# V projection of the attention layer: paired high/low weight products in full PSUM banks, with corrections scaled on the Scalar engine

A Trainium2 kernel in raw Bass, reviewed for correctness before it was run.

## The reference

~~~python
import jax, jax.numpy as jnp
from jax import lax
import numpy as np
D_MODEL = 1024
BATCH = 1
SEQ = 256
DEPTH = 2
N_MIXERS = 2
N_HEADS = 16
HEAD_DIM = D_MODEL // N_HEADS
MOBA_BLOCK = 256
MOBA_TOPK = 3
Q_CHUNK = 128
POOL_WINDOWS = (2, 4, 8, 16)
N_POOL_GROUPS = len(POOL_WINDOWS)
POOL_GROUP_DIM = D_MODEL // N_POOL_GROUPS
D_FF = ((8 * D_MODEL // 3 + 127) // 128) * 128
N_ATTN_LAYERS = (DEPTH + N_MIXERS - 1) // N_MIXERS
N_POOL_LAYERS = DEPTH // N_MIXERS
EPS = 1e-6
NEG = -1e30
kernel_name = "hybrid_moba_pool_macaron"
def rmsnorm(x, g):
    xf = x.astype(jnp.float32)
    y = xf * lax.rsqrt(jnp.mean(xf * xf, axis=-1, keepdims=True) + EPS)
    return (y * g.astype(jnp.float32)).astype(x.dtype)
def swiglu(h, w_gate, w_up, w_down):
    return (jax.nn.silu(h @ w_gate) * (h @ w_up)) @ w_down
def alibi_slopes(n_heads):
    return jnp.exp2(-8.0 * jnp.arange(1, n_heads + 1, dtype=jnp.float32) / n_heads)
def moba_attention(h, w_qkv, w_o):
    B, S, D = h.shape
    H, dh, BS = N_HEADS, HEAD_DIM, MOBA_BLOCK
    qkv = h @ w_qkv
    q, k, v = jnp.split(qkv, 3, axis=-1)
    q = q.reshape(B, S, H, dh).astype(jnp.float32) * (dh ** -0.5)
    k = k.reshape(B, S, H, dh).astype(jnp.float32)
    v = v.reshape(B, S, H, dh).astype(jnp.float32)
    nb = -(-S // BS)
    pad = nb * BS - S
    k_pad = jnp.pad(k, ((0, 0), (0, pad), (0, 0), (0, 0)))
    v_pad = jnp.pad(v, ((0, 0), (0, pad), (0, 0), (0, 0)))
    k_blk = k_pad.reshape(B, nb, BS, H, dh).transpose(0, 3, 1, 2, 4)
    v_blk = v_pad.reshape(B, nb, BS, H, dh).transpose(0, 3, 1, 2, 4)
    k_mean = jnp.mean(k_blk, axis=3)
    slopes = alibi_slopes(H)
    n_sel = min(MOBA_TOPK, nb)
    b_ix = jnp.arange(B)[:, None, None, None]
    h_ix = jnp.arange(H)[None, None, :, None]
    def chunk(ci):
        t0 = ci * Q_CHUNK
        qc = lax.dynamic_slice_in_dim(q, t0, Q_CHUNK, axis=1)
        tpos = t0 + jnp.arange(Q_CHUNK, dtype=jnp.int32)
        j = t0 // BS
        gate = jnp.einsum('bchd,bhnd->bchn', qc, k_mean)
        gate = jnp.where(jnp.arange(nb) < j, gate, NEG)
        _, sel = lax.top_k(gate, n_sel)
        valid = jnp.arange(n_sel) < j
        kg = k_blk[b_ix, h_ix, sel]
        vg = v_blk[b_ix, h_ix, sel]
        kpos_sel = sel[..., None] * BS + jnp.arange(BS, dtype=jnp.int32)
        dist_sel = (tpos[None, :, None, None, None] - kpos_sel).astype(jnp.float32)
        s_sel = jnp.einsum('bchd,bchksd->bchks', qc, kg)
        s_sel = s_sel - slopes[None, None, :, None, None] * dist_sel
        s_sel = jnp.where(valid[None, None, None, :, None], s_sel, NEG)
        k_own = lax.dynamic_slice_in_dim(k_pad, j * BS, BS, axis=1)
        v_own = lax.dynamic_slice_in_dim(v_pad, j * BS, BS, axis=1)
        kpos_own = j * BS + jnp.arange(BS, dtype=jnp.int32)
        dist_own = tpos[:, None] - kpos_own[None, :]
        s_own = jnp.einsum('bchd,bshd->bchs', qc, k_own)
        s_own = s_own - slopes[None, None, :, None] * dist_own.astype(jnp.float32)[None, :, None, :]
        s_own = jnp.where((dist_own >= 0)[None, :, None, :], s_own, NEG)
        scores = jnp.concatenate([s_sel.reshape(B, Q_CHUNK, H, n_sel * BS), s_own], axis=-1)
        p = jax.nn.softmax(scores, axis=-1)
        p_sel = p[..., :n_sel * BS].reshape(B, Q_CHUNK, H, n_sel, BS)
        o = (jnp.einsum('bchks,bchksd->bchd', p_sel, vg)
             + jnp.einsum('bchs,bshd->bchd', p[..., n_sel * BS:], v_own))
        return o
    outs = lax.map(chunk, jnp.arange(S // Q_CHUNK, dtype=jnp.int32))
    o = outs.transpose(1, 0, 2, 3, 4).reshape(B, S, D).astype(h.dtype)
    return o @ w_o
def pool_mixer(h, w_pool, scale):
    B, S, D = h.shape
    G = POOL_GROUP_DIM
    hf = h.astype(jnp.float32)
    csum = jnp.concatenate([jnp.zeros((B, 1, D), jnp.float32), lax.cumsum(hf, axis=1)], axis=1)
    t = jnp.arange(S, dtype=jnp.int32)
    groups = []
    for g, w in enumerate(POOL_WINDOWS):
        c = csum[:, :, g * G:(g + 1) * G]
        lo = jnp.maximum(t + 1 - w, 0)
        win_sum = c[:, 1:] - c[:, lo]
        cnt = jnp.minimum(t + 1, w).astype(jnp.float32)
        groups.append(win_sum / cnt[None, :, None] - hf[:, :, g * G:(g + 1) * G])
    y = jnp.stack(groups, axis=2).astype(h.dtype)
    y = jnp.einsum('bsgc,gce->bsge', y, w_pool).reshape(B, S, D)
    return y * scale
def setup_inputs(seed: int = 0) -> dict:
    key = jax.random.key(seed)
    ks = jax.random.split(key, 11)
    f32 = jnp.float32
    x = jax.random.normal(ks[0], (BATCH, SEQ, D_MODEL), f32)
    ln_gains = 1.0 + 0.02 * jax.random.normal(ks[1], (DEPTH, 3, D_MODEL), f32)
    ffn_w_gate = jax.random.normal(ks[2], (DEPTH, 2, D_MODEL, D_FF), f32) * D_MODEL ** -0.5
    ffn_w_up = jax.random.normal(ks[3], (DEPTH, 2, D_MODEL, D_FF), f32) * D_MODEL ** -0.5
    ffn_w_down = jax.random.normal(ks[4], (DEPTH, 2, D_FF, D_MODEL), f32) * D_FF ** -0.5
    attn_w_qkv = jax.random.normal(ks[5], (N_ATTN_LAYERS, D_MODEL, 3 * D_MODEL), f32) * D_MODEL ** -0.5
    attn_w_o = jax.random.normal(ks[6], (N_ATTN_LAYERS, D_MODEL, D_MODEL), f32) * D_MODEL ** -0.5
    pool_w = jax.random.normal(ks[7], (N_POOL_LAYERS, N_POOL_GROUPS, POOL_GROUP_DIM, POOL_GROUP_DIM), f32) * POOL_GROUP_DIM ** -0.5
    pool_scale = 1.0 + 0.1 * jax.random.normal(ks[8], (N_POOL_LAYERS, D_MODEL), f32)
    final_gain = 1.0 + 0.02 * jax.random.normal(ks[9], (D_MODEL,), f32)
    return {"x": x, "ln_gains": ln_gains, "ffn_w_gate": ffn_w_gate, "ffn_w_up": ffn_w_up,
            "ffn_w_down": ffn_w_down, "attn_w_qkv": attn_w_qkv, "attn_w_o": attn_w_o,
            "pool_w": pool_w, "pool_scale": pool_scale, "final_gain": final_gain}
def reference(x, ln_gains, ffn_w_gate, ffn_w_up, ffn_w_down, attn_w_qkv, attn_w_o, pool_w, pool_scale, final_gain):
    for i in range(DEPTH):
        h = rmsnorm(x, ln_gains[i, 0])
        x = x + 0.5 * swiglu(h, ffn_w_gate[i, 0], ffn_w_up[i, 0], ffn_w_down[i, 0])
        h = rmsnorm(x, ln_gains[i, 1])
        m = i // N_MIXERS
        if i % N_MIXERS == 0:
            x = x + moba_attention(h, attn_w_qkv[m], attn_w_o[m])
        else:
            x = x + pool_mixer(h, pool_w[m], pool_scale[m])
        h = rmsnorm(x, ln_gains[i, 2])
        x = x + 0.5 * swiglu(h, ffn_w_gate[i, 1], ffn_w_up[i, 1], ffn_w_down[i, 1])
    return rmsnorm(x, final_gain)
_drawn_inputs = setup_inputs
def setup_inputs(seed=0):
    import zlib
    import numpy as np
    out = dict(_drawn_inputs(seed))
    spreads = {}
    factors = {}
    for name, (base, spread) in spreads.items():
        noise = np.random.default_rng([zlib.crc32(name.encode()), seed]).standard_normal(out[name].shape)
        drawn = base * np.exp(spread * noise) if base else spread * noise
        out[name] = __import__('jax').numpy.asarray(drawn.astype(out[name].dtype))
    for name, factor in factors.items():
        out[name] = (out[name] * factor).astype(out[name].dtype)
    return out
~~~

## The kernel before

This version passed the check below.

Parts that the change does not touch are left out, as marked.

~~~python
from contextlib import ExitStack
import concourse.bass as bass
from concourse import mybir
def build_trunk(nc, x_in, ln_gains, w_gate, w_up, w_down, w_qkv, w_o, pool_w, pool_scale, final_gain, out):
    f32 = mybir.dt.float32
    f32r = mybir.dt.float32r
    ALU = mybir.AluOpType
    ACT = mybir.ActivationFunctionType
    AX = mybir.AxisListType
    P = 128
    SEQ, D = x_in.shape[1], x_in.shape[2]
    F = w_gate.shape[3]
    DC = D // P
    FC = F // P
    TT = SEQ // P
    DB = DC // 2
    GW = 256
    GM = GW // P
    GROUPS = F // GW
    HD = 64
    HEADS = D // HD
    QH = GW // HD
    QUADS = HEADS // QH
    WINDOWS = (2, 4, 8, 16)
    NPG = len(WINDOWS)
    EPS = 1e-6
    NEG = -1e30
    ROWS = DC * GW
    RAW = 3
    FIRST = 3
    STEPS = ((0,), (1,), (2, 3), (4, 5), (6, 7))
    PAIRS = ((0, 1), (2, 3), (4, 5), (6, 7))
    SPL = 4
    EARLY = 6
    DOWN_CHUNKS = [min(DC, FC - c) for c in range(0, FC, DC)]
    OW = 512
    TK = ROWS // OW
    TOKEN_CHUNKS = [min(TK, FC - c) for c in range(0, FC, TK)]
    assert F % GW == 0 and SEQ == 2 * P and GM * D == ROWS and D == 2 * OW
    GU_TILES = 2 * GROUPS
    DOWN_TILES = DB * len(DOWN_CHUNKS)
    assert DOWN_TILES == 2 * len(TOKEN_CHUNKS)
    FFN_TILES = GU_TILES + DOWN_TILES
    ATT_TILES = 4 * QUADS
    COUNTS = 3 + 3 * NPG
    CONSTS = COUNTS + 1 + 5 + NPG * 3 * TT
# ... lines 47 to 50 left out
    TILES = FFN3 + FFN_TILES
    FFN_BASE = (FFN0, FFN1, FFN2, FFN3)
    FFN_NORM = (0, 2, 3, 5)
    NEXT_NORM = (1, 3, 4)
    FOLDS = (0, 1, 2, 3, 4, 5)
    FIRST_HALF = (0, 0, 1, 0)
    def gu_half(f, j):
        return 4 * ((j + FIRST_HALF[f]) % 2)
    def down_bank(f, d):
        return (gu_half(f, GROUPS) + d) % 8
    def first_pieces(n):
        return STEPS if n == 0 else PAIRS
    def step_of(k):
        return [s for s, ks in enumerate(STEPS) if k in ks][0]
    def step_tiles(s):
        return [(n, s if n == 0 else s - 1) for n in range(FIRST) if n == 0 or s]
    def stats_bank(norm):
        return {0: 7, 1: 4, 2: 7, 3: 3, 4: 4, 5: 7}[norm]
    ctx = ExitStack()
    with ctx:
        def sb(name, shape, dt=f32):
            return ctx.enter_context(nc.sbuf_tensor(name, shape, dt))
        def sem(name):
            return ctx.enter_context(nc.semaphore(name))
        raw = sb("raw", [P, RAW, ROWS])
        w_hi = sb("w_hi", [P, SPL, ROWS], f32r)
        w_lo = sb("w_lo", [P, SPL, ROWS], f32r)
        x = sb("x", [P, DC, SEQ])
        xg = sb("xg", [P, DC, 2, SEQ], f32r)
        xg_hi, xg_lo = xg[:, :, 0, :], xg[:, :, 1, :]
        h_all = sb("h_all", [P, FC, 2, SEQ], f32r)
        o_hi, o_lo = h_all[:, 0:DC, 0, :], h_all[:, 0:DC, 1, :]
        NORM_ROWS = 6 * DC
        gains_rows = sb("gains_rows", [NORM_ROWS, P])
        late_rows = sb("late_rows", [DC, P])
        gains = sb("gains", [P, 64])
        ident = sb("ident", [P, P])
        ones = sb("ones", [P, P])
        table = sb("table", [P, 2])
        sq_sum = sb("sq_sum", [P, SEQ])
        mean = sb("mean", [P, SEQ + TT])
        rms_sq = sb("rms_sq", [P, SEQ + TT])
        rstd = sb("rstd", [P, SEQ + TT])
        rstd_t = rstd[:, 0:SEQ]
        rstd_p = rstd[:, SEQ:SEQ + TT]
        half_rstd = sb("half_rstd", [P, SEQ])
        scratch = sb("scratch", [P, 4, GM * SEQ])
        g_sb, s_sb, u_sb, h_sb = [scratch[:, c, :].rearrange("p (m t) -> p m t", m=GM) for c in range(4)]
        q_sb, k_sb = [scratch[:, 2 * c:2 * c + 2, :].rearrange("p b (m t) -> p b m t", m=GM) for c in range(2)]
        pool_u = scratch[:, :, :].rearrange("p g (t e) -> p g t e", t=TT)
        v_sb = sb("v_sb", [P, 2, TT, GW])
        SC = 3 * P
# ... lines 103 to 117 left out
        psum = ctx.enter_context(nc.psum_tensor("psum", [P, 8, 2 * SEQ], f32))
# ... lines 119 to 131 left out
        ACT_COLS = 3 * P
# ... lines 133 to 166 left out
        h_lo_done = sem("h_lo_done")
        y_done = sem("y_done")
        y_sum = sem("y_sum")
        x_T = sem("x_T")
        wo_pair = sem("wo_pair")
        pool_pair = sem("pool_pair")
        pooled = sem("pooled")
        pool_product = sem("pool_product")
        x_done = sem("x_done")
        xg_hi_done = sem("xg_hi_done")
        xg_lo_done = sem("xg_lo_done")
        sq_done = sem("sq_done")
        sq_added = sem("sq_added")
        sq_sum_done = sem("sq_sum_done")
        stats_done = sem("stats_done")
        inv_mean_done = sem("inv_mean_done")
        root_done = sem("root_done")
        newton = sem("newton")
        rstd_done = sem("rstd_done")
        half_rstd_done = sem("half_rstd_done")
        gains_T = sem("gains_T")
        gains_done = sem("gains_done")
        qkv_scaled = sem("qkv_scaled")
        first_v = sem("first_v")
        qk_corr = sem("qk_corr")
        qk_sum = sem("qk_sum")
        score_done = sem("score_done")
        score_biased = sem("score_biased")
        max_done = sem("max_done")
        exp_done = sem("exp_done")
        inv_done = sem("inv_done")
        prob_done = sem("prob_done")
        probT_done = sem("probT_done")
        probT_copied = sem("probT_copied")
        pv_done = sem("pv_done")
        o_hi_done = sem("o_hi_done")
        o_lo_done = sem("o_lo_done")
        inv_cnt_done = sem("inv_cnt_done")
        pool_u_scaled = [sem(f"pool_u_scaled{t}") for t in range(TT)]
        last_but_one_squared = sem("last_but_one_squared")
        last_but_one_added = sem("last_but_one_added")
        gain_loaded = sem("gain_loaded")
        token_sum = sem("token_sum")
        token_half = sem("token_half")
        x_tok_T = sem("x_tok_T")
        x_tok_copied = sem("x_tok_copied")
        x_tok_done = sem("x_tok_done")
        token_squared = sem("token_squared")
        out_gained = sem("out_gained")
# ... lines 216 to 223 left out
        poolw_v = pool_w.rearrange("l g (m p) e -> l p g m e", p=P)
        def col_tile(ring, n):
            return ring[:, n % SPL, :].rearrange("p (k f) -> p k f", k=DC)
        def row_tile(ring, n):
            return ring[:, n % SPL, :].rearrange("p (m d) -> p m d", m=GM)
        def down_tile(f, pair, part):
            return FFN_BASE[f] + GU_TILES + len(DOWN_CHUNKS) * pair + part
        def token_tile(o, part):
            return FFN3 + GU_TILES + len(TOKEN_CHUNKS) * o + part
        def token_cols(ring, n, chunks):
            return ring[:, 0:chunks * OW].rearrange("p (s k f) -> p k s f", s=2, k=chunks)
        def tile_size(n):
            for f, n0 in enumerate(FFN_BASE):
                at = n - n0 - GU_TILES
                if 0 <= at < DOWN_TILES:
                    if f == 3:
                        return TOKEN_CHUNKS[at % len(TOKEN_CHUNKS)] * OW
                    return DOWN_CHUNKS[at % len(DOWN_CHUNKS)] * GW
            return ROWS
        def loads(n):
            return n // RAW + 1 + len([i for i in range(token_tile(0, 0), n + 1) if i % RAW == n % RAW])
        GAIN_COL = [0, DC, 2 * DC, 3 * DC, 4 * DC, 5 * DC]
        POOL_SCALE_COL = 6 * DC
        def gain(norm, d):
            return gains[:, GAIN_COL[norm] + d:GAIN_COL[norm] + d + 1]
        def head_bank(quad, hh):
            return (4, 5, 6, 7)[hh] if quad < QUADS - 1 else (1, 2, 0, 3)[hh]
        def o_bank(quad):
            return 3 if quad < QUADS - 1 else 1
        def v_acc(j, t):
            return psum[:, 0, t * GW:(t + 1) * GW] if j else psum[:, 6 + t, 0:GW]
        def qk_acc(s):
            return psum[:, 2 * s:2 * s + 2, :]
        def wait_y(eng, f, d):
            if d % 2 == 0:
                eng.wait_ge(y_done, DB * f + d // 2 + 1)
            else:
                eng.wait_ge(tile_used, down_tile(f, d // 2, len(DOWN_CHUNKS) - 1) + 1)
        def wait_pair(eng, norm, c):
            if norm == 2:
                if c < DB - 1:
                    eng.wait_ge(wo_pair, c + 1)
                else:
                    eng.wait_ge(tile_used, FFN1)
            else:
                if c < DB - 1:
                    eng.wait_ge(pool_pair, c + 1)
                else:
                    eng.wait_ge(pooled, 1)
        block = ctx.enter_context(nc.Block())
        @block.sync
        def _(sp):
            x_v = x_in[0].rearrange("(t p) d -> p t d", p=P)
            def load(n, dst_shape, src):
                if n >= RAW:
# ... lines 279 to 342 left out
        def _(pool):
            built = [0]
            def step(ins):
                built[0] += 1
                ins.then_inc(consts_built, 1)
                pool.wait_ge(consts_built, built[0])
            step(pool.memset(ident[:, :], 0.0))
# ... lines 350 to 380 left out
        def _(pe):
            def weights(n):
                pe.wait_ge(lo_split, n + 1)
            def mm(out, stationary, moving, start=False, stop=False):
                return nc.tensor.matmul(out, stationary, moving, start=start, stop=stop, skip_group_check=True)
            def passes(out, hi, lo, rhi, rlo, start, stop):
# ... lines 387 to 410 left out
            def ffn(f):
# ... lines 412 to 473 left out
                def token_down_last():
# ... lines 475 to 478 left out
                    for s, out in enumerate((token_acc(1, 1)[:, 0:GW], last_share)):
                        if s == 1:
                            pe.wait_ge(x_tok_copied, 1)
                        for c in range(TOKEN_CHUNKS[part]):
# ... lines 483 to 485 left out
                            last = mm(out, h_all[:, k, 1, toks], hi[:, c, s, :], stop=(k == FC - 1))
                        last.then_inc(tile_used if s else token_half, 1)
                if f == 0:
                    for s in range(len(STEPS)):
# ... lines 490 to 566 left out
            ffn(0)
            def column_product(n, banks, norm=None, stats_norm=None):
                hi, lo = col_tile(w_hi, n), col_tile(w_lo, n)
                for k in range(DC):
# ... lines 571 to 574 left out
                    last = split_products([(banks[m], hi[:, k, m * P:(m + 1) * P], lo[:, k, m * P:(m + 1) * P],
                                            xg[:, k], k == 0, k == DC - 1) for m in range(GM)])
                last.then_inc(tile_used, 1)
            def row_product(n, src_hi, src_lo, first=False, final=False, halfway=None):
                hi, lo = row_tile(w_hi, n), row_tile(w_lo, n)
                for d in range(DC):
                    if halfway and d == DC // 2:
                        halfway()
                    for m in range(GM):
                        cols = slice(d * P, (d + 1) * P)
                        last = passes(y_acc(d), hi[:, m, cols], lo[:, m, cols], src_hi[:, m, :], src_lo[:, m, :],
                                      start=(first and m == 0 and d % 2 == 0), stop=(final and m == GM - 1))
                    if final and d % 2 and d < DC - 1:
                        last.then_inc(wo_pair, 1)
                last.then_inc(tile_used, 1)
            def qkv_tile(j, s, norm=None, stats_norm=None):
                n = ATT0 + 3 * j + s
                weights(n)
                if s == 0:
                    if j:
                        pe.wait_ge(qkv_scaled, 3 * j)
                    else:
                        pe.wait_ge(x_done, DC + 6)
                elif s == 1:
                    if j > 1:
                        pe.wait_ge(o_lo_done, j - 1)
                elif j:
                    pe.wait_ge(qkv_scaled, 3 * j + 1)
                if s < 2:
                    column_product(n, (2 * s, 2 * s + 1), norm, stats_norm)
                    return
                hi, lo = col_tile(w_hi, n), col_tile(w_lo, n)
                for t in range(TT):
                    toks = slice(t * P, (t + 1) * P)
                    for k in range(DC):
                        out = v_acc(j, t)
                        mm(out, xg_hi[:, k, toks], hi[:, k, :], start=(k == 0))
                        mm(out, xg_hi[:, k, toks], lo[:, k, :])
                        last = mm(out, xg_lo[:, k, toks], hi[:, k, :], stop=(k == DC - 1))
                    if j == 0 and t == 0:
                        last.then_inc(first_v, 1)
                last.then_inc(tile_used, 1)
            def out_tile(j, halfway=None):
                n = ATT0 + 3 * QUADS + j
                weights(n)
                pe.wait_ge(o_lo_done, j + 1)
                chunks = slice(GM * j, GM * (j + 1))
                row_product(n, o_hi[:, chunks, :], o_lo[:, chunks, :], first=(j == 0), final=(j == QUADS - 1),
                            halfway=halfway)
            def head_rows(hh):
                return slice(HD * (hh % 2), HD * (hh % 2) + HD)
            def scores(j, half):
                heads = (2 * half, 2 * half + 1)
                if half == 0:
                    pe.wait_ge(qkv_scaled, 3 * j + 2)
                elif j == 0:
                    pe.wait_ge(qkv_scaled, 3)
                elif j == QUADS - 1:
                    pe.wait_ge(o_lo_done, j)
                    pe.wait_ge(qkv_scaled, 3 * QUADS)
                for hh in heads:
                    H = QH * j + hh
                    if H >= QH:
# ... lines 638 to 644 left out
            def transposes(j, half):
                for hh in (2 * half, 2 * half + 1):
                    H = QH * j + hh
# ... lines 648 to 703 left out
            for g in range(NPG):
                pe.wait_ge(xg_lo_done, 4 * DC + GM * (g + 1))
                for t in range(TT):
                    toks = slice(t * P, (t + 1) * P)
                    for m in range(GM):
# ... lines 709 to 714 left out
                        last = mm(out, xg_lo[:, k, toks], whi[:, g, m, :], stop=(m == GM - 1))
                last.then_inc(pool_product if g < NPG - 1 else tile_used, 1)
            pe.wait_ge(inv_mean_done, 5)
            pe.wait_ge(consts_built, CONSTS)
# ... lines 719 to 731 left out
        def _(act):
            def split_hi(n):
# ... lines 734 to 736 left out
                if n >= SPL:
                    act.wait_ge(tile_used, n - SPL + 1)
                size = tile_size(n)
                nc.scalar.activation(w_hi[:, n % SPL, 0:size], raw[:, n % RAW, 0:size], ACT.Copy).then_inc(hi_split, 1)
            def round_chunk(norm, d):
                if norm == 0:
# ... lines 743 to 758 left out
            def gate_up(f):
                n0, g0 = FFN_BASE[f], f * GROUPS
                for j in range(GROUPS):
# ... lines 762 to 768 left out
                    nc.scalar.activation(s_sb, g_sb, ACT.Silu).then_inc(silu_done, 1)
                    act.wait_ge(tile_used, n0 + 2 * j + 2)
                    nc.scalar.activation(u_sb, corr_part(b + GM, GM), ACT.Copy).then_inc(up_corr, 1)
                    if f or j:
                        split_hi(n0 + 2 * j + 1 + SPL)
                    act.wait_ge(h_done, g0 + j + 1)
                    nc.scalar.activation(h_all[:, GM * j:GM * (j + 1), 0, :], h_sb, ACT.Copy).then_inc(h_hi_done, 1)
            def load_root():
                nc.scalar.activation(table[:, 1:2], table[:, 0:1], ACT.Sqrt)
# ... lines 778 to 799 left out
            def token_down():
# ... lines 801 to 804 left out
                for t in range(TT):
                    act.wait_ge(x_tok_T, t + 1)
                    nc.scalar.activation(x_tok[:, t, :], psum[:, 2 * t:2 * t + 2, :].rearrange("p b c -> p (b c)"),
                                         ACT.Copy).then_inc(x_tok_copied, 1)
                for i in range(2, len(TOKEN_CHUNKS)):
                    split_hi(n + i + SPL)
                for o in range(2):
                    for t in range(TT):
# ... lines 813 to 827 left out
                        if o == 1:
                            root(6 + t, rstd_p[:, t:t + 1])
                            act.wait_ge(rstd_done, 7 + t)
                            act.wait_ge(out_gained, t + 1)
                            ours = out_cols(t, 0, ACT_COLS)
                            nc.scalar.activation(ours, ours, ACT.Copy,
                                                 scale=rstd_p[:, t:t + 1]).then_inc(out_scaled_act, 1)
                            act.wait_ge(out_scaled_act, t + 1)
                            act.wait_ge(out_scaled_dve, 2 * t + 2)
# ... lines 837 to 851 left out
            for s, chunks in enumerate(STEPS):
# ... lines 853 to 855 left out
                for n, i in step_tiles(s):
# ... lines 857 to 859 left out
                    nc.scalar.activation(w_hi[:, n, piece], raw[:, n, piece],
                                         ACT.Copy).then_inc(hi_split if final else first_hi[n], 1)
                    if n == 0 and s > 1:
                        for d in chunks:
# ... lines 864 to 867 left out
            for half in range(2):
# ... lines 869 to 873 left out
                nc.scalar.activation(w_hi[:, FIRST, part], raw[:, FIRST % RAW, part],
                                     ACT.Copy).then_inc(hi_split if half else half_hi, 1)
            copy_gate(0, 0)
            split_hi(SPL)
            root(0)
            gate_up(0)
            down(0)
            root(1, rstd)
            def exps(H):
                b, hh = H % 2, H % QH
                act.wait_ge(max_done, H + 1)
                nc.scalar.activation(prob[:, hh, 0:P], score[:, b, 0:P], ACT.Exp, bias=neg_max[:, b, 0:1],
                                     accum_out=row_sum[:, b, 0:1])
                nc.scalar.activation(prob[:, hh, P:SC], score[:, b, P:SC], ACT.Exp, bias=neg_max[:, b, 1:2],
                                     accum_out=row_sum[:, b, 1:2]).then_inc(exp_done, 1)
            def copy_probT(j, hh):
                H = QH * j + hh
                act.wait_ge(probT_done, H + 1)
                nc.scalar.activation(probT[:, hh, :], bank(head_bank(j, hh))[:, 0:SC],
                                     ACT.Copy).then_inc(probT_copied, 1)
            def copy_corrections(j, s):
                act.wait_ge(tile_used, ATT0 + 3 * j + s + 1)
                nc.scalar.activation((q_sb, k_sb)[s][:, j % 2], qk_acc(s)[:, :, SEQ:2 * SEQ],
                                     ACT.Copy).then_inc(qk_corr, 1)
            copy_corrections(0, 0)
            copy_corrections(0, 1)
            split_hi(ATT0 + SPL)
            split_hi(ATT0 + 1 + SPL)
            for j in range(QUADS):
                if j < QUADS - 1:
                    for hh in range(QH):
                        exps(QH * j + hh)
                    for s in range(2):
                        split_hi(ATT0 + 3 * j + 2 + s + SPL)
                        copy_corrections(j + 1, s)
                    for hh in range(QH):
                        copy_probT(j, hh)
                else:
                    for half in range(2):
                        heads = (2 * half, 2 * half + 1)
                        for hh in heads:
                            exps(QH * j + hh)
                        split_hi(ATT0 + 3 * j + 2 + half + SPL)
                        for hh in heads:
                            copy_probT(j, hh)
                split_hi(ATT0 + 3 * j + 4 + SPL)
                act.wait_ge(pv_done, QH * (j + 1))
                nc.scalar.activation(o_hi[:, GM * j:GM * (j + 1), :], acc_bank(o_bank(j)),
                                     ACT.Copy).then_inc(o_hi_done, 1)
            split_hi(ATT0 + ATT_TILES - 2 + SPL)
            mixer_boundary(2, FFN1)
            split_hi(ATT0 + ATT_TILES - 1 + SPL)
            root(2)
            gate_up(1)
            down(1)
            root(3)
            gate_up(2)
            down(2)
            root(4, rstd_p)
            act.wait_ge(rstd_done, 5)
            for g in range(NPG):
                if g < NPG // 2:
                    act.wait_ge(pool_product, NPG // 2)
                else:
                    act.wait_ge(tile_used, POOL0 + 1)
                nc.scalar.activation(pool_u[:, g, 0, :], pool_acc(g, 0), ACT.Copy,
                                     scale=rstd_p[:, 0:1]).then_inc(pool_u_scaled[0], 1)
            mixer_boundary(5, FFN3)
            split_hi(POOL0 - 1 + SPL)
            split_hi(POOL0 + SPL)
# ... lines 944 to 948 left out
        def _(dve):
            def split_lo(n):
# ... lines 951 to 954 left out
                nc.vector.tensor_tensor(w_lo[:, n % SPL, 0:size], raw[:, n % RAW, 0:size],
                                        w_hi[:, n % SPL, 0:size].bitcast(f32), ALU.subtract).then_inc(lo_split, 1)
            def rest_chunk(norm, d):
                dve.wait_ge(xg_hi_done, norm * DC + (d if norm else STEPS[step_of(d)][-1]) + 1)
# ... lines 959 to 964 left out
                nc.vector.scalar_tensor_tensor(out=xg_lo[:, d, :], in0=src, scalar=gain(norm, d),
                                               in1=xg_hi[:, d, :].bitcast(f32),
                                               op0=ALU.mult, op1=ALU.subtract).then_inc(xg_lo_done, 1)
            def add_squares(norm, c):
                dve.wait_ge(sq_done, norm * DB + c + 1)
                if c > 1:
                    dve.wait_ge(sq_added, FOLDS.index(norm) * (DB - 1) + c - 1)
                nc.vector.tensor_tensor(sq[:, 0:2, :], sq[:, 0:2, :], sq[:, 2 * c:2 * c + 2, :],
                                        ALU.add).then_inc(sq_added, 1)
            def fold_squares(norm):
                dve.wait_ge(sq_added, (FOLDS.index(norm) + 1) * (DB - 1))
                nc.vector.tensor_tensor(sq_sum[:, :], sq[:, 0, :], sq[:, 1, :], ALU.add).then_inc(sq_sum_done, 1)
            steps = [0]
            def newton_step(ins):
                steps[0] += 1
                ins.then_inc(newton, 1)
                dve.wait_ge(newton, steps[0])
            def inverse_mean(norm, cols=slice(0, SEQ), between=None):
                dve.wait_ge(stats_done, norm + 1)
                newton_step(nc.vector.tensor_scalar(mean[:, cols], psum[:, stats_bank(norm), cols], 1.0 / D, EPS,
# ... lines 985 to 988 left out
            def refine_rstd(norm, cols=slice(0, SEQ)):
# ... lines 990 to 994 left out
                nc.vector.scalar_tensor_tensor(out=r, in0=rr, scalar=1.5, in1=r,
                                               op0=ALU.add, op1=ALU.mult).then_inc(rstd_done, 1)
                dve.wait_ge(rstd_done, norm + 1)
            rstd_m = rstd_t.unsqueeze(1).broadcast_to([P, GM, SEQ])
            half_rstd_m = half_rstd[:, :].unsqueeze(1).broadcast_to([P, GM, SEQ])
            def add_gate(f, j):
                dve.wait_ge(gate_corr, f * GROUPS + j + 1)
                nc.vector.tensor_tensor(g_sb, main_part(gu_half(f, j), GM), g_sb, ALU.add).then_inc(gate_sum, 1)
            def gate_up(f):
                n0, g0 = FFN_BASE[f], f * GROUPS
                nc.vector.tensor_scalar(half_rstd[:, :], rstd_t, 0.5, None, ALU.mult).then_inc(half_rstd_done, 1)
                for j in range(GROUPS):
                    b = gu_half(f, j)
                    if f or j:
                        add_gate(f, j)
                    dve.wait_ge(gate_sum, g0 + j + 1)
                    nc.vector.tensor_tensor(g_sb, g_sb, rstd_m, ALU.mult).then_inc(gate_scaled, 1)
                    split_lo(n0 + 2 * j + SPL if f or j else SPL + 1)
                    dve.wait_ge(up_corr, g0 + j + 1)
                    nc.vector.tensor_tensor(u_sb, main_part(b + GM, GM), u_sb, ALU.add).then_inc(up_sum, 1)
                    dve.wait_ge(up_sum, g0 + j + 1)
                    dve.wait_ge(half_rstd_done, f + 1)
                    nc.vector.tensor_tensor(u_sb, u_sb, half_rstd_m, ALU.mult).then_inc(up_scaled, 1)
                    dve.wait_ge(up_scaled, g0 + j + 1)
                    dve.wait_ge(silu_done, g0 + j + 1)
                    nc.vector.tensor_tensor(h_sb, s_sb, u_sb, ALU.mult).then_inc(h_done, 1)
                    if f or j:
                        split_lo(n0 + 2 * j + 1 + SPL)
# ... lines 1023 to 1026 left out
            def add_y(f, d):
                both = psum[:, down_bank(f, d), :]
                wait_y(dve, f, d)
                nc.vector.tensor_tensor(x[:, d, :], both[:, SEQ:2 * SEQ], x[:, d, :], ALU.add).then_inc(y_sum, 1)
                dve.wait_ge(y_sum, DC * f + d + 1)
                nc.vector.tensor_tensor(x[:, d, :], both[:, 0:SEQ], x[:, d, :], ALU.add).then_inc(x_done, 1)
            def down(f):
                norm = NEXT_NORM[f]
                for pair in range(DB):
# ... lines 1036 to 1039 left out
                    if f == 2 and pair == DB - 1:
                        dve.wait_ge(sq_added, FOLDS.index(4) * (DB - 1) + DB - 2)
                        nc.vector.tensor_tensor(sq_sum[:, :], sq[:, 0, :], sq[:, 1, :], ALU.add).then_inc(sq_added, 1)
                    else:
                        split_lo(n + 1 + SPL)
# ... lines 1045 to 1067 left out
            def add_token_sums(o, t):
# ... lines 1069 to 1075 left out
                xs = x_tok[:, t, o * OW:(o + 1) * OW]
                nc.vector.tensor_tensor(xs, token_acc(t, o), xs, ALU.add).then_inc(x_tok_done, 1)
                dve.wait_ge(gain_loaded, 16)
                dve.wait_ge(x_tok_done, TT * o + t + 1)
                width = OW
                if o == 1 and t == TT - 1:
                    dve.wait_ge(tile_used, TILES)
                    nc.vector.tensor_tensor(xs[:, GW:OW], last_share, xs[:, GW:OW], ALU.add).then_inc(x_tok_done, 1)
                    width = GW
                apply_gain(t, o * OW, width)
            def apply_gain(t, at, width):
                nc.vector.scalar_tensor_tensor(out=out_cols(t, at, at + width), in0=x_tok[:, t, at:at + width],
                                               scalar=D ** 0.5, in1=gain_row[:, at:at + width], op0=ALU.mult,
                                               op1=ALU.mult).then_inc(out_gained, 1)
            def token_rstd(t):
                dve.wait_ge(token_squared, TT + t + 1)
# ... lines 1092 to 1094 left out
                if t == TT - 1:
                    dve.wait_ge(token_squared, 2 * TT + 1)
                    newton_step(nc.vector.tensor_tensor(m, m, token_sums[:, t, 2:3], ALU.add))
                nc.vector.reciprocal(rstd_p[:, t:t + 1], m).then_inc(inv_mean_done, 1)
                if t == TT - 1:
                    apply_gain(t, OW + GW, GW)
                refine_rstd(6 + t, slice(SEQ + t, SEQ + t + 1))
            def token_down():
# ... lines 1103 to 1109 left out
                for t in range(TT):
                    add_token_sums(1, t)
                    token_rstd(t)
                    for ours in (out_cols(t, OW, D), out_cols(t, ACT_COLS, OW)):
                        nc.vector.tensor_scalar(ours, ours, rstd_p[:, t:t + 1], None,
                                                ALU.mult).then_inc(out_scaled_dve, 1)
            def split_lo_ahead(n, half):
                dve.wait_ge(hi_split, n + 1)
                part = slice(half * ROWS // 2, (half + 1) * ROWS // 2)
                nc.vector.tensor_tensor(w_lo[:, n % SPL, part], raw[:, n % RAW, part], w_hi[:, n % SPL, part].bitcast(f32),
                                        ALU.subtract).then_inc(lo_split if half else up_half, 1)
            def mixer_boundary(norm, scalar, per_chunk=False, split_ahead=None):
                for c in range(DB + 1):
                    if c < DB:
# ... lines 1124 to 1131 left out
                        else:
                            ins = nc.vector.scalar_tensor_tensor(out=xs, in0=pair, scalar=scalar, in1=xs,
                                                                 op0=ALU.mult, op1=ALU.add)
                        ins.then_inc(x_done, 2)
                    if c:
                        rest_chunk(norm, 2 * c - 2)
# ... lines 1138 to 1143 left out
            dve.wait_ge(gains_T, 1)
            nc.vector.tensor_copy(gains[:, 0:NORM_ROWS], psum[:, 0, 0:NORM_ROWS]).then_inc(gains_done, 1)
            dve.wait_ge(gains_done, 1)
            for s, chunks in enumerate(STEPS):
# ... lines 1148 to 1180 left out
            dve.wait_ge(late_T, 1)
            nc.vector.tensor_copy(gains[:, NORM_ROWS:NORM_ROWS + DC], psum[:, stats_bank(0), SEQ:SEQ + DC]).then_inc(gains_done, 1)
            inverse_mean(0, between=lambda: split_lo_half(1))
            add_gate(0, 0)
            split_lo(SPL)
            refine_rstd(0)
            gate_up(0)
            dve.wait_ge(consts_built, COUNTS)
            nc.vector.reciprocal(count[:, :, :], count[:, :, :]).then_inc(inv_cnt_done, 1)
            down(0)
            inverse_mean(1, slice(0, SEQ + TT))
            refine_rstd(1, slice(0, SEQ + TT))
            def qkv_scale(j, s):
                if s < 2:
                    done = 2 * j + s + 1
                    qk = (q_sb, k_sb)[s][:, j % 2]
                    dve.wait_ge(qk_corr, done)
                    nc.vector.tensor_tensor(qk, qk_acc(s)[:, :, 0:SEQ], qk, ALU.add).then_inc(qk_sum, 1)
                    dve.wait_ge(qk_sum, done)
                if s == 0:
                    ins = nc.vector.scalar_tensor_tensor(out=qk, in0=qk, scalar=HD ** -0.5, in1=rstd_m,
                                                         op0=ALU.mult, op1=ALU.mult)
                elif s == 1:
                    ins = nc.vector.tensor_tensor(qk, qk, rstd_m, ALU.mult)
                else:
                    for t in range(TT):
                        if j == 0 and t == 0:
                            dve.wait_ge(first_v, 1)
                        else:
                            dve.wait_ge(tile_used, ATT0 + 3 * j + s + 1)
                        ins = nc.vector.tensor_scalar(v_sb[:, j % 2, t, :], v_acc(j, t),
                                                      rstd_p[:, t:t + 1], None, ALU.mult)
                ins.then_inc(qkv_scaled, 1)
            def bias_and_max(j, hh):
                H = QH * j + hh
                b = H % 2
                slope = 2.0 ** (-8.0 * (H + 1) / HEADS)
                dve.wait_ge(score_done, H + 1)
                nc.vector.scalar_tensor_tensor(out=score[:, b, :], in0=dist[:, :], scalar=-slope,
                                               in1=bank(head_bank(j, hh))[:, 0:SC], op0=ALU.mult,
                                               op1=ALU.add).then_inc(score_biased, 1)
                dve.wait_ge(score_biased, H + 1)
                nc.vector.tensor_reduce(neg_max[:, b, 0:1], score[:, b, 0:P], AX.X, ALU.max, negate=True)
                nc.vector.tensor_reduce(neg_max[:, b, 1:2], score[:, b, P:SC], AX.X, ALU.max,
                                        negate=True).then_inc(max_done, 1)
            def normalise(H):
                b, hh = H % 2, H % QH
                dve.wait_ge(exp_done, H + 1)
                nc.vector.reciprocal(row_inv[:, b, :], row_sum[:, b, :]).then_inc(inv_done, 1)
                dve.wait_ge(inv_done, H + 1)
                nc.vector.tensor_scalar(prob[:, hh, 0:P], prob[:, hh, 0:P], row_inv[:, b, 0:1], None, ALU.mult)
                nc.vector.tensor_scalar(prob[:, hh, P:SC], prob[:, hh, P:SC], row_inv[:, b, 1:2], None,
                                        ALU.mult).then_inc(prob_done, 1)
            dve.wait_ge(consts_built, CONSTS)
            qkv_scale(0, 0)
            qkv_scale(0, 1)
# ... lines 1237 to 1286 left out
            for g in range(NPG):
# ... lines 1288 to 1291 left out
                else:
                    dve.wait_ge(tile_used, POOL0 + 1)
                nc.vector.tensor_scalar(pool_u[:, g, 1, :], pool_acc(g, 1), rstd_p[:, 1:2], None,
                                        ALU.mult).then_inc(pool_u_scaled[1], 1)
            dve.wait_ge(gains_done, 2)
            mixer_boundary(5, lambda d: gains[:, POOL_SCALE_COL + d:POOL_SCALE_COL + d + 1], per_chunk=True,
# ... lines 1298 to 1304 left out
_INS = ["x", "ln_gains", "ffn_w_gate", "ffn_w_up", "ffn_w_down", "attn_w_qkv", "attn_w_o", "pool_w", "pool_scale",
        "final_gain"]
def kernel(**inputs):
# ... lines 1308 to 1312 left out
    for name in _INS:
        a = np.ascontiguousarray(inputs[name])
        arrays[f"in_{name}_dram"] = a
        args.append(nc.dram_tensor(f"in_{name}_dram", a.shape, mybir.dt.from_np(a.dtype), kind="ExternalInput").ap())
    shape = inputs["x"].shape
    out = nc.dram_tensor("out_dram", shape, mybir.dt.float32, kind="ExternalOutput").ap()
# ... lines 1319 to 1322 left out
~~~

## The change

The V projection needs three split products per contraction chunk. The change stores the high and low weight parts in one tensor, so that one 512-column matmul of `xg_hi` produces the main product and the high-by-low correction side by side; `xg_lo` times the high weights is then added to the correction half. Each token tile now has a whole PSUM bank. ScalarE scales the correction half by `rstd_p` into `v_sb`, and VectorE adds the scaled main half with one fused instruction, which cuts the matmul instructions per chunk from three to two.

~~~diff
--- before.py
+++ after.py
@@ -72,10 +72,10 @@
             return ctx.enter_context(nc.sbuf_tensor(name, shape, dt))
         def sem(name):
             return ctx.enter_context(nc.semaphore(name))
         raw = sb("raw", [P, RAW, ROWS])
-        w_hi = sb("w_hi", [P, SPL, ROWS], f32r)
-        w_lo = sb("w_lo", [P, SPL, ROWS], f32r)
+        w_parts = sb("w_parts", [P, 2, SPL, ROWS], f32r)
+        w_hi, w_lo = w_parts[:, 0], w_parts[:, 1]
         x = sb("x", [P, DC, SEQ])
         xg = sb("xg", [P, DC, 2, SEQ], f32r)
         xg_hi, xg_lo = xg[:, :, 0, :], xg[:, :, 1, :]
         h_all = sb("h_all", [P, FC, 2, SEQ], f32r)
@@ -187,8 +187,9 @@
         gains_T = sem("gains_T")
         gains_done = sem("gains_done")
         qkv_scaled = sem("qkv_scaled")
         first_v = sem("first_v")
+        v_corr = sem("v_corr")
         qk_corr = sem("qk_corr")
         qk_sum = sem("qk_sum")
         score_done = sem("score_done")
         score_biased = sem("score_biased")
@@ -250,9 +251,9 @@
             return (4, 5, 6, 7)[hh] if quad < QUADS - 1 else (1, 2, 0, 3)[hh]
         def o_bank(quad):
             return 3 if quad < QUADS - 1 else 1
         def v_acc(j, t):
-            return psum[:, 0, t * GW:(t + 1) * GW] if j else psum[:, 6 + t, 0:GW]
+            return psum[:, (0 if j else 6) + t, :]
         def qk_acc(s):
             return psum[:, 2 * s:2 * s + 2, :]
         def wait_y(eng, f, d):
             if d % 2 == 0:
@@ -602,16 +603,18 @@
                     pe.wait_ge(qkv_scaled, 3 * j + 1)
                 if s < 2:
                     column_product(n, (2 * s, 2 * s + 1), norm, stats_norm)
                     return
-                hi, lo = col_tile(w_hi, n), col_tile(w_lo, n)
+                hi = col_tile(w_hi, n)
+                both = w_parts[:, :, n % SPL, :].rearrange("p s (k f) -> p s k f", k=DC)
                 for t in range(TT):
                     toks = slice(t * P, (t + 1) * P)
-                    for k in range(DC):
-                        out = v_acc(j, t)
-                        mm(out, xg_hi[:, k, toks], hi[:, k, :], start=(k == 0))
-                        mm(out, xg_hi[:, k, toks], lo[:, k, :])
-                        last = mm(out, xg_lo[:, k, toks], hi[:, k, :], stop=(k == DC - 1))
+                    for k0 in range(0, DC, 2):
+                        for k in (k0, k0 + 1):
+                            mm(v_acc(j, t).rearrange("p (s f) -> p s f", s=2), xg_hi[:, k, toks], both[:, :, k, :],
+                               start=(k == 0))
+                        for k in (k0, k0 + 1):
+                            last = mm(v_acc(j, t)[:, GW:2 * GW], xg_lo[:, k, toks], hi[:, k, :], stop=(k == DC - 1))
                     if j == 0 and t == 0:
                         last.then_inc(first_v, 1)
                 last.then_inc(tile_used, 1)
             def out_tile(j, halfway=None):
@@ -894,11 +897,21 @@
             def copy_corrections(j, s):
                 act.wait_ge(tile_used, ATT0 + 3 * j + s + 1)
                 nc.scalar.activation((q_sb, k_sb)[s][:, j % 2], qk_acc(s)[:, :, SEQ:2 * SEQ],
                                      ACT.Copy).then_inc(qk_corr, 1)
+            def scale_v_corrections(j):
+                act.wait_ge(rstd_done, 2)
+                for t in range(TT):
+                    if j == 0 and t == 0:
+                        act.wait_ge(first_v, 1)
+                    else:
+                        act.wait_ge(tile_used, ATT0 + 3 * j + 3)
+                    nc.scalar.activation(v_sb[:, j % 2, t, :], v_acc(j, t)[:, GW:2 * GW], ACT.Copy,
+                                         scale=rstd_p[:, t:t + 1]).then_inc(v_corr, 1)
             copy_corrections(0, 0)
             copy_corrections(0, 1)
             split_hi(ATT0 + SPL)
+            scale_v_corrections(0)
             split_hi(ATT0 + 1 + SPL)
             for j in range(QUADS):
                 if j < QUADS - 1:
                     for hh in range(QH):
@@ -915,8 +928,10 @@
                             exps(QH * j + hh)
                         split_hi(ATT0 + 3 * j + 2 + half + SPL)
                         for hh in heads:
                             copy_probT(j, hh)
+                if j < QUADS - 1:
+                    scale_v_corrections(j + 1)
                 split_hi(ATT0 + 3 * j + 4 + SPL)
                 act.wait_ge(pv_done, QH * (j + 1))
                 nc.scalar.activation(o_hi[:, GM * j:GM * (j + 1), :], acc_bank(o_bank(j)),
                                      ACT.Copy).then_inc(o_hi_done, 1)
@@ -1203,14 +1218,12 @@
                 elif s == 1:
                     ins = nc.vector.tensor_tensor(qk, qk, rstd_m, ALU.mult)
                 else:
                     for t in range(TT):
-                        if j == 0 and t == 0:
-                            dve.wait_ge(first_v, 1)
-                        else:
-                            dve.wait_ge(tile_used, ATT0 + 3 * j + s + 1)
-                        ins = nc.vector.tensor_scalar(v_sb[:, j % 2, t, :], v_acc(j, t),
-                                                      rstd_p[:, t:t + 1], None, ALU.mult)
+                        dve.wait_ge(v_corr, TT * j + t + 1)
+                        ins = nc.vector.scalar_tensor_tensor(out=v_sb[:, j % 2, t, :], in0=v_acc(j, t)[:, 0:GW],
+                                                             scalar=rstd_p[:, t:t + 1], in1=v_sb[:, j % 2, t, :],
+                                                             op0=ALU.mult, op1=ALU.add)
                 ins.then_inc(qkv_scaled, 1)
             def bias_and_max(j, hh):
                 H = QH * j + hh
                 b = H % 2
~~~

## The check

The check is the build for the chip, then a run in the instruction-level simulator with its race detector on. The run must end, and the outputs must be finite and agree with the reference within bounds. The ways it can end:

A. it passes
B. a data race: two accesses to the same memory (SBUF, PSUM or DRAM) that nothing orders, a PSUM bank conflict among them
C. a semaphore race: a wait that different increments can meet, or an increment or clear that is not ordered with a wait and can change what the wait sees
D. deadlock or hang: instructions wait on each other for ever, whether the build finds the cycle, the simulator stops, or the run times out
E. NaN or inf turns up in an output or on the way
F. wrong values: finite, but they differ from the reference by more than the check allows
G. a read of memory that was never written or still holds another tile's data, or an access out of bounds
H. the build refuses the kernel: no space, an operand or instruction that the hardware rules do not allow, or a check of the builder such as low-precision accumulation
I. the chip stops the program with an error

## The review, before the run

**Least trusted place: PSUM bank 1 in the last quad.**
- `v_acc` used to put both token halves of quads 1–3 in bank 0. It is now `psum[:, (0 if j else 6) + t, :]`, so V(3, t=0) fills bank 0 and V(3, t=1) fills bank 1.
- `head_bank` is unchanged. For `quad == QUADS - 1` it returns `(1, 2, 0, 3)[hh]`, so head 12 puts its scores in bank 1.
- DVE reads those scores from `bank(head_bank(j, hh))[:, 0:SC]`, columns 0–383. These cover all of V's main half (0–255) and half of its corrections (256–511).

What orders the two, in numbers:
- `qkv_scaled` rises once per tile, so Q(3), K(3) and V(3) bring it to 10, 11 and 12.
- `scores(3, 0)` waits `pe.wait_ge(qkv_scaled, 3 * j + 2)`, which is 11. That covers Q and K only.
- The wait for 12, `pe.wait_ge(qkv_scaled, 3 * QUADS)`, is in the half-1 branch. That was right when V lived only in bank 0, the bank of head 14.
- The new readers of bank 1 are ACT's `v_acc(j, t)[:, GW:2 * GW]` and DVE's `in0=v_acc(j, t)[:, 0:GW]` with t=1. Of the `qkv_scaled` increments, only 12 reports that both have finished.

Other possible ordering:
- ACT runs `scale_v_corrections(3)` after `copy_probT(2, *)`. A PE wait on `probT_copied` for quad 2 can therefore be met before ACT or DVE reads V(3).
- The `o_lo_done` wait in `scores` is also in the half-1 branch.
- The PE schedule is partly hidden. If scores(3,0) preceded V(3), the V wait (`3*j+1` = 10) would not protect the scores in bank 1 either.

So the PE write of head 12's scores is unordered with the ACT and DVE reads of V(3,1). The Trainium skill's PSUM page says a TensorE write must not meet another engine's access in one bank and quadrant, even at other columns. Here the columns overlap as well.

**Checked and found safe.**
- Quad 0: V is in banks 6 and 7. `scores(0,0)` uses 4 and 5, and `scores(0,1)` waits for `qkv_scaled` 3.
- Quads 1 and 2: V(j) takes banks 0–1 after Q(j) is scaled (`3*j+1`). Q(j+1) waits for `3*(j+1)`, so V(j) has been read. Heads use 4–7 and output uses 3.
- Quad 0 bank reuse: the `x_done` wait of DC+6 covers the FFN down results in banks 6 and 7. `stats_bank(1)` is 4.
- `v_corr`: ACT adds two per quad and DVE waits `TT * j + t + 1`, so counts match for all four quads.
- `v_sb` reuse: ACT writes slot (j+1)%2 after waiting for `pv_done` of quad j-1 at the end of the previous trip. DVE's in-place add waits on `v_corr`.
- `rstd_p`: ACT waits for `rstd_done` 2 before using it as scale.
- Accumulation: the k=0 matmul with `start` writes all 512 columns. Later main and low products add to columns already written. `skip_group_check=True` covers the missing stop on the first half.
- Operands: the output is 512 fp32 values, one bank. The two moving runs are SPL·ROWS = 8192 elements apart. DVE has one PSUM input. `w_hi` and `w_lo` are views of the same size as before.
- Numerics: rstd·main + rstd·corrections equals the earlier scaled sum.
- Deadlock: `scale_v_corrections(j + 1)` needs V(j+1), whose weights ACT split one trip earlier. The hidden DVE order must normalise quad j before scaling V(j+1), and that is the remaining deadlock risk.

Chances: A 9%, B 77%, C 2%, D 5%, E 1%, F 3%, G 1%, H 2%, I 0%.
Forecast: B

## The result

The version failed with a data race.

~~~text
RaceCondition: Single-core race (core 0)
WRITE(v_sb) without proper synchronization with prior op READ(v_sb) which is Pool instruction #30, but this WRITE is only synchronized with Pool instructions through #20.
Prior Instruction I-449 :  PL TensorScalarAffineSelect wait:S[consts_built]>=24 out=[dt.float32@band_set+256:[[2048, 128], [1, 256]]] in=[R[Pool_zero], dt.float32@v_sb_set:[[1024, 128], [1, 256]]] base=-128 pattern=[[1, 256]] channel_multiplier=-1 compare_op=AluOpType.is_ge fill_value=nan  update:S[consts_built]++1
Current Instruction I-6215 : ACT Activation wait:S[first_v]>=1 out=[dt.float32@v_sb_set:[[1024, 128], [1, 256]]] in=[dt.float32@psum_set+3328:[[4096, 128], [1, 256]], 0, dt.float32@rstd_set+256:[[258, 128], [1, 1]], 0] func=ActivationFunctionType.Copy  update:S[v_corr]++1
  F
~~~

## The repair

A later version passed the same check. Against the failing version:

~~~diff
--- before.py
+++ after.py
@@ -246,19 +246,20 @@
         GAIN_COL = [0, DC, 2 * DC, 3 * DC, 4 * DC, 5 * DC]
         POOL_SCALE_COL = 6 * DC
         def gain(norm, d):
             return gains[:, GAIN_COL[norm] + d:GAIN_COL[norm] + d + 1]
         def head_bank(quad, hh):
             return (4, 5, 6, 7)[hh] if quad < QUADS - 1 else (1, 2, 0, 3)[hh]
         def o_bank(quad):
             return 3 if quad < QUADS - 1 else 1
         def v_acc(j, t):
-            return psum[:, (0 if j else 6) + t, :]
+            first_bank = 6 if j == 0 else 4 if j == QUADS - 1 else 0
+            return psum[:, first_bank + t, :]
         def qk_acc(s):
             return psum[:, 2 * s:2 * s + 2, :]
         def wait_y(eng, f, d):
             if d % 2 == 0:
                 eng.wait_ge(y_done, DB * f + d // 2 + 1)
             else:
                 eng.wait_ge(tile_used, down_tile(f, d // 2, len(DOWN_CHUNKS) - 1) + 1)
         def wait_pair(eng, norm, c):
             if norm == 2:
@@ -593,54 +594,57 @@
                 weights(n)
                 if s == 0:
                     if j:
                         pe.wait_ge(qkv_scaled, 3 * j)
                     else:
                         pe.wait_ge(x_done, DC + 6)
                 elif s == 1:
                     if j > 1:
                         pe.wait_ge(o_lo_done, j - 1)
-                elif j:
+                elif 0 < j < QUADS - 1:
                     pe.wait_ge(qkv_scaled, 3 * j + 1)
                 if s < 2:
                     column_product(n, (2 * s, 2 * s + 1), norm, stats_norm)
                     return
                 hi = col_tile(w_hi, n)
                 both = w_parts[:, :, n % SPL, :].rearrange("p s (k f) -> p s k f", k=DC)
                 for t in range(TT):
                     toks = slice(t * P, (t + 1) * P)
+                    if j == QUADS - 1:
+                        pe.wait_ge(probT_copied, QH * (j - 1) + t + 1)
                     for k0 in range(0, DC, 2):
                         for k in (k0, k0 + 1):
                             mm(v_acc(j, t).rearrange("p (s f) -> p s f", s=2), xg_hi[:, k, toks], both[:, :, k, :],
                                start=(k == 0))
                         for k in (k0, k0 + 1):
                             last = mm(v_acc(j, t)[:, GW:2 * GW], xg_lo[:, k, toks], hi[:, k, :], stop=(k == DC - 1))
                     if j == 0 and t == 0:
                         last.then_inc(first_v, 1)
                 last.then_inc(tile_used, 1)
             def out_tile(j, halfway=None):
                 n = ATT0 + 3 * QUADS + j
                 weights(n)
+                if j == 0:
+                    pe.wait_ge(qkv_scaled, 3 * QUADS)
                 pe.wait_ge(o_lo_done, j + 1)
                 chunks = slice(GM * j, GM * (j + 1))
                 row_product(n, o_hi[:, chunks, :], o_lo[:, chunks, :], first=(j == 0), final=(j == QUADS - 1),
                             halfway=halfway)
             def head_rows(hh):
                 return slice(HD * (hh % 2), HD * (hh % 2) + HD)
             def scores(j, half):
                 heads = (2 * half, 2 * half + 1)
                 if half == 0:
                     pe.wait_ge(qkv_scaled, 3 * j + 2)
                 elif j == 0:
                     pe.wait_ge(qkv_scaled, 3)
                 elif j == QUADS - 1:
                     pe.wait_ge(o_lo_done, j)
-                    pe.wait_ge(qkv_scaled, 3 * QUADS)
                 for hh in heads:
                     H = QH * j + hh
                     if H >= QH:
                         pe.wait_ge(probT_copied, H - QH + 1)
                 for q, keys, cols in ((slice(0, P), slice(0, P), slice(0, P)),
                                       (slice(P, SEQ), slice(0, SEQ), slice(P, SC))):
                     for hh in heads:
                         last = mm(bank(head_bank(j, hh))[:, cols], q_sb[head_rows(hh), j % 2, half, q],
                                                 k_sb[head_rows(hh), j % 2, half, keys], start=True, stop=True)
@@ -893,18 +897,19 @@
                 H = QH * j + hh
                 act.wait_ge(probT_done, H + 1)
                 nc.scalar.activation(probT[:, hh, :], bank(head_bank(j, hh))[:, 0:SC],
                                      ACT.Copy).then_inc(probT_copied, 1)
             def copy_corrections(j, s):
                 act.wait_ge(tile_used, ATT0 + 3 * j + s + 1)
                 nc.scalar.activation((q_sb, k_sb)[s][:, j % 2], qk_acc(s)[:, :, SEQ:2 * SEQ],
                                      ACT.Copy).then_inc(qk_corr, 1)
             def scale_v_corrections(j):
+                act.wait_ge(consts_built, CONSTS)
                 act.wait_ge(rstd_done, 2)
                 for t in range(TT):
                     if j == 0 and t == 0:
                         act.wait_ge(first_v, 1)
                     else:
                         act.wait_ge(tile_used, ATT0 + 3 * j + 3)
                     nc.scalar.activation(v_sb[:, j % 2, t, :], v_acc(j, t)[:, GW:2 * GW], ACT.Copy,
                                          scale=rstd_p[:, t:t + 1]).then_inc(v_corr, 1)
             copy_corrections(0, 0)
~~~

## Which parts matter

Each of these was run through the same check:

- the repair without its part at lines 602 to 602 (from `elif j:`) of the failing version: passed the check
- the repair without its part at lines 637 to 637 (from `pe.wait_ge(qkv_scaled, 3 * QUADS)`) of the failing version: passed the check
- only the part of the repair at lines 902 to 902 (from `act.wait_ge(rstd_done, 2)`) of the failing version: failed with a data race ("PsumBankConflict: PSUM bank conflict (core 0): Activation READ(psum) and the earlier PE WRITE(psum) both use PSUM bank 1, partitions 0-31, and nothing orders them: the earlier instruction is PE instruction #1560 and engine Activation is only synchronized with PE instructions through #1551. Two engines may not access one 2048-byte PSUM bank within the same 32-partition quadrant at the same time, reads included and whether or not their bytes overlap (here partitions 0-127 on PE and 0-127 on Activation): the bank is one single-ported RAM per partition and t")
- the repair without its part at lines 255 to 255 (from `return psum[:, (0 if j else 6) + t, :]`) of the failing version: failed with a data race ("PsumBankConflict: PSUM bank conflict (core 0): PE WRITE(psum) and the earlier DVE READ(psum) both use PSUM bank 0, partitions 0-31, and nothing orders them: the earlier instruction is DVE instruction #279 and engine PE is only synchronized with DVE instructions through #277. Two engines may not access one 2048-byte PSUM bank within the same 32-partition quadrant at the same time, reads included and whether or not their bytes overlap (here partitions 0-127 on DVE and 0-127 on PE): the bank is one single-ported RAM per partition and the hardware does not a")
- the repair without its part at lines 611 to 611 (from `for k0 in range(0, DC, 2):`) of the failing version: failed with a data race ("PsumBankConflict: PSUM bank conflict (core 0): Activation READ(psum) and the earlier PE WRITE(psum) both use PSUM bank 4, partitions 0-31, and nothing orders them: the earlier instruction is PE instruction #1530 and engine Activation is only synchronized with PE instructions through #1510. Two engines may not access one 2048-byte PSUM bank within the same 32-partition quadrant at the same time, reads included and whether or not their bytes overlap (here partitions 0-127 on PE and 0-127 on Activation): the bank is one single-ported RAM per partition and t")
- the repair without its part at lines 623 to 623 (from `pe.wait_ge(o_lo_done, j + 1)`) of the failing version: failed with a data race ("PsumBankConflict: PSUM bank conflict (core 0): PE WRITE(psum) and the earlier Activation READ(psum) both use PSUM bank 4, partitions 0-31, and nothing orders them: the earlier instruction is Activation instruction #187 and engine PE is only synchronized with Activation instructions through #186. Two engines may not access one 2048-byte PSUM bank within the same 32-partition quadrant at the same time, reads included and whether or not their bytes overlap (here partitions 0-127 on Activation and 0-127 on PE): the bank is one single-ported RAM per partition")

## Why

The first report concerns SBUF, not PSUM. The ACT write goes to `v_sb_set` at offset 0, reads `psum_set+3328` (6·512 + 256, the correction half of bank 6) and takes its scale from `rstd_set+256`. That is `scale_v_corrections(0)` with t=0. The other party is a Pool select that reads the same bytes of `v_sb` and writes `band_set`. Pool thus uses `v_sb` as scratch while it builds the constants; those lines are left out, and the message shows it.

**Why it used to be safe.** Among the lines shown, DVE alone wrote `v_sb` in attention, and `dve.wait_ge(consts_built, CONSTS)` stands directly before `qkv_scale(0, 0)`. The change adds ACT as an earlier writer. Before its first write, `scale_v_corrections(0)` itself waits only for `rstd_done` 2 and `first_v`.

**The arithmetic.** COUNTS = 3 + 3·4 = 15 and CONSTS = 15 + 1 + 5 + 24 = 45. The select waits for 24, so it is step 25. DVE raises `rstd_done` to 2 in `refine_rstd(1, ...)`, after `dve.wait_ge(consts_built, COUNTS)` but before its CONSTS wait. ACT therefore inherits 15 Pool steps. The message's gap, #30 against #20, is 10, which equals 25 − 15.

**First cure.** `act.wait_ge(consts_built, CONSTS)` waits for all 45 steps and so truly orders the write. The run with only this part no longer reports `v_sb`. It fails on a second fault.

**Second fault.** That run reports an ACT read and a PE write in bank 1 with nothing between them. V(3, t=1) sat in bank 1, which is also head 12's bank by `head_bank`. Of `qkv_scaled`, `scores(3, 0)` awaited only 11, while 12 was awaited in half 1; its `probT_copied` waits, 9 and 10, say nothing of V(3). ACT's read of V(3,1) follows `tile_used` for V(3), and nothing in the shown code keeps head 12's scores from coming before that read. For quads 1 and 2, Q(j+1) waits for `3 * j` of its own j, which counts V(j). This points to V(3,1) against head 12's scores. The message does not name the trip.

**Second cure.** Three parts work together:
- `v_acc` puts V(3) in banks 4 and 5, away from quad 3's heads.
- `pe.wait_ge(probT_copied, QH * (j - 1) + t + 1)` waits for 9, then 10, so heads 8 and 9 have left banks 4 and 5. Without it, a run reports ACT and PE in bank 4.
- `pe.wait_ge(qkv_scaled, 3 * QUADS)` in `out_tile(0)` holds back the output products until V(3) has been read. Without it, a run reports a PE write against an ACT read in bank 4; in that run the old wait for 12 in `scores` was gone too.

These add ordering or separate the storage. They do not merely silence the check.

**No part of the cure.** Narrowing `elif j:` and deleting the wait from `scores` only relax old waits. Leaving out either one still passed.

**Not settled.** The run without the `v_acc` line fails in bank 0 between PE and DVE. In that run the two old waits were already relaxed, so V(3,0) over Q(3) could be meant. The full repair without the CONSTS wait was not run, nor was moving the wait for 12 into half 0 of `scores` with V left in banks 0 and 1.

## On a chip

Yes, wherever the accesses overlap in time or come in the wrong order: nothing in the code makes ACT wait for Pool's read of `v_sb`, so the band could be built from V data, though Pool may usually have finished by then. The bank 1 fault is worse: the Trainium skill's PSUM page says that two engines in one bank and quadrant at once raise `PSUM_COLLISION`, with wrong data read. No chip run is shown.

## The review in hindsight

The letter was right, but the fault reported first was missed. The bank 1 conflict named as the least trusted place is borne out: the run with only the CONSTS wait reports ACT against PE in bank 1 as the next failure, though without naming the trip.

The missed step is "`v_sb` reuse: ACT writes slot (j+1)%2 after waiting for `pv_done` of quad j-1 at the end of the previous trip." It treats only reuse from quad to quad. The write of j=0 has no earlier quad, and nothing was said about who used `v_sb` before it. That Pool reads it cannot be seen in the lines shown.

A sign was visible, however: DVE has `dve.wait_ge(consts_built, CONSTS)` just before `qkv_scale(0, 0)`, while the new ACT writer has no such wait. Part of DVE's work had moved to ACT, so each DVE wait in front of that work needed a counterpart or a reason to be dropped. The check of `rstd_p` followed one such wait to ACT, and this one was not followed.

For bank 1 the deciding step was setting the new `v_acc` beside the unchanged `head_bank` and counting 11 against 12.

## What to carry to other kernels

When work moves from one engine to another, list every wait the old engine had passed before it, those well above the moved lines included, and check that the new engine has each one directly or through a chain. Ask also who used the buffer before the first trip, since setup code may borrow it. When a PSUM operand grows into another bank, go through every function that names that bank and recount the waits that guarded the old one.
